# A change to a kernel

A Trainium2 kernel in Tile. Each change is traced through the code before it is run; then its result is given, and at the end why.

## The inputs

From the reference program:

~~~python
D_MODEL = 1024
BATCH = 1
SEQ = 256
DEPTH = 1
SSD_HEAD_DIM = 64
D_SSD = D_MODEL
SSD_HEADS = D_SSD // SSD_HEAD_DIM
SSD_GROUPS = 2
D_STATE = 128
CONV_W = 4
SSD_CHUNK = 128
CONV_DIM = D_SSD + 2 * SSD_GROUPS * D_STATE
DSA_HEADS = 8
DSA_HEAD_DIM = 64
D_DSA = DSA_HEADS * DSA_HEAD_DIM
D_LAT = 128
IDX_HEADS = 4
IDX_DIM = 64
TOPK_MAX = 256
Q_BLOCK = 128
MEM_LEN = 256
MEM_HEADS = 4
MEM_HEAD_DIM = 128
D_MEMG = MEM_HEADS * MEM_HEAD_DIM
D_MIX = D_SSD + D_DSA + D_MEMG
SPLIT_SIZES = (D_SSD,
               CONV_DIM,
               SSD_HEADS,
               DSA_HEADS * D_LAT,
               D_LAT,
               IDX_HEADS * IDX_DIM,
               IDX_DIM,
               IDX_HEADS,
               D_MEMG)
N_IN = sum(SPLIT_SIZES)
N_EXPERTS = 32
TOP_K = 4
D_FF = D_MODEL
SWIGLU_LIMIT = 7.0
SWIGLU_ALPHA = 1.702
EXPERT_BLOCK = 256
ALPHA = (2 * DEPTH) ** 0.25
BETA = (8 * DEPTH) ** -0.25
LN_EPS = 1e-5
RMS_EPS = 1e-6
F32 = jnp.float32
~~~

The reference program's inputs, by name, type and shape:

~~~text
x: float32 [1, 256, 1024]
mem: float32 [1, 256, 1024]
ln_in_g: float32 [1024]
ln_in_b: float32 [1024]
w_in: float32 [1, 1024, 4564]
conv_w: float32 [1, 4, 1536]
conv_b: float32 [1, 1536]
dt_bias: float32 [1, 16]
a_log: float32 [1, 16]
d_skip: float32 [1, 16]
ssd_norm_g: float32 [1, 1024]
kv_norm_g: float32 [1, 128]
w_uv: float32 [1, 8, 128, 64]
w_mem_k: float32 [1, 1024, 512]
w_mem_v: float32 [1, 1024, 512]
w_out: float32 [1, 2048, 1024]
ln1_g: float32 [1, 1024]
ln1_b: float32 [1, 1024]
router_w: float32 [1, 1024, 32]
router_b: float32 [1, 32]
w_gu: float32 [1, 32, 1024, 2048]
b_gu: float32 [1, 32, 2048]
w_down: float32 [1, 32, 1024, 1024]
b_down: float32 [1, 32, 1024]
ln2_g: float32 [1, 1024]
ln2_b: float32 [1, 1024]
~~~

## The kernel

This version passes the check below. Parts that the changes do not touch are left out, as marked.

~~~python
import math
import concourse.bass as bass
import concourse.tile as tile
from concourse import mybir
F32 = mybir.dt.float32
F32R = mybir.dt.float32r
I32 = mybir.dt.int32
AF = mybir.ActivationFunctionType
OP = mybir.AluOpType
AX = mybir.AxisListType
PSUM = bass.MemoryType.PSUM
DRAM = bass.MemoryType.DRAM
D = 1024
NE = 32
ALPHA = 2.0 ** 0.25
NEG = -3.0e38
REPL = -3.4e38
SLOTS = 64
RING = 5
RING2 = 1
NAT = ()
LOOK = 3
PRE = 6
STG = 4
TSTG = 3
# ... lines 26 to 28 left out
NKV = 452
def _bcast(ap, n, parts=128):
    return bass.AP(tensor=ap.tensor, offset=ap.offset, ap=[[0, parts], [1, n]])
def moe_layer(tc, x, mem, ln_in_g, ln_in_b, w_in, conv_w, conv_b, dt_bias, a_log, d_skip, ssd_norm_g,
              kv_norm_g, w_uv, w_mem_k, w_mem_v, w_out, ln1_g, ln1_b, router_w, router_b, w_gu, b_gu,
              w_down, b_down, ln2_g, ln2_b, out, dbg=None):
    nc = tc.nc
    V, A, T, G = nc.vector, nc.scalar, nc.tensor, nc.gpsimd
    x2, mem2, out2 = x[0], mem[0], out[0]
    def dump(name, ap):
        if dbg and name in dbg:
            nc.sync.dma_start(out=dbg[name], in_=ap)
    def mark(name):
        if dbg is not None and "marks" in dbg:
            dbg["marks"].append((nc.next_id(), name))
    def mm(o, l, r, start=True, stop=True):
        T.matmul(o, lhsT=l, rhs=r, start=start, stop=stop)
    ring = tc.alloc_tile_pool(name="ring", bufs=RING)
    pp = tc.alloc_tile_pool(name="pp", bufs=1)
    sm = tc.alloc_tile_pool(name="sm", bufs=4)
    dram = tc.alloc_tile_pool(name="dr", bufs=1, space=DRAM)
# ... lines 50 to 53 left out
    def raw_tile():
        i = count[0] % sum(n for _, n in rings)
        count[0] += 1
        for pool, n in rings:
            if i < n:
                return pool.tile([128, 2048], F32, name="raw", tag="raw", bufs=n)
            i -= n
    def fetch(srcs, kk, n):
        raw = raw_tile()
        v = raw[:, :kk * n].rearrange("p (k n) -> p k n", k=kk)
        for off, src in srcs:
            nc.sync.dma_start(out=v[:, :, off:off + src.shape[-1]], in_=src)
        return raw, kk, n
    def split(fetched):
        raw, kk, n = fetched
        pool, size, bufs = stage["s"]
        kn = size // n
        for k0 in range(0, kk, kn):
            hi = pool.tile([128, kn * n], F32R, name="whi", tag="whi", bufs=bufs, padded_shape=[128, size])
            lo = pool.tile([128, kn * n], F32R, name="wlo", tag="wlo", bufs=bufs, padded_shape=[128, size])
            src = raw[:, k0 * n:(k0 + kn) * n]
            A.copy(out=hi, in_=src)
            V.tensor_tensor(out=lo, in0=src, in1=hi.bitcast(F32), op=OP.subtract)
            for k in range(kn):
                yield k0 + k, hi[:, k * n:(k + 1) * n], lo[:, k * n:(k + 1) * n]
    def rsqrt(dst, src, scale, eps, w):
        ve = sm.tile([128, w], F32, name="rs_v", tag="rs_v")
        V.tensor_scalar(out=ve, in0=src, scalar1=scale, scalar2=eps, op0=OP.mult, op1=OP.add)
        y = sm.tile([128, w], F32, name="rs_y", tag="rs_y")
        t = sm.tile([128, w], F32, name="rs_t", tag="rs_t")
        V.tensor_scalar(out=y.bitcast(I32), in0=ve.bitcast(I32), scalar1=1, scalar2=None,
                        op0=OP.logical_shift_right)
        V.tensor_scalar(out=y.bitcast(I32), in0=y.bitcast(I32), scalar1=-1.0, scalar2=float(0x5f3759df),
                        op0=OP.mult, op1=OP.add)
        for i in range(3):
            V.tensor_tensor(out=t, in0=y, in1=y, op=OP.mult)
            V.tensor_tensor(out=t, in0=t, in1=ve, op=OP.mult)
            V.tensor_scalar(out=t, in0=t, scalar1=-0.5, scalar2=1.5, op0=OP.mult, op1=OP.add)
            V.tensor_tensor(out=dst if i == 2 else y, in0=y, in1=t, op=OP.mult)
    def layer_norm(dst, src, g, b):
        st = sm.tile([128, 2, 6], F32, name="ln_st", tag="ln_st")
        mv = sm.tile([128, 2], F32, name="ln_mv", tag="ln_mv")
        rs = sm.tile([128, 1], F32, name="ln_rs", tag="ln_rs")
        for i in range(2):
            V.bn_stats(out=st[:, i, :], in_=src[:, i * 512:(i + 1) * 512])
        V.bn_aggr(out=mv, in_=st)
        rsqrt(rs, mv[:, 1:2], 1.0, 1e-5, 1)
        V.tensor_scalar(out=dst, in0=src, scalar1=mv[:, 0:1], scalar2=rs, op0=OP.subtract, op1=OP.mult)
        V.tensor_tensor(out=dst, in0=dst, in1=g, op=OP.mult)
        V.tensor_tensor(out=dst, in0=dst, in1=b, op=OP.add)
    H = pp.tile([128, 2, D], F32, name="H")
    jp = pp.tile([128, 128], F32, name="jp")
    G.iota(jp, pattern=[[1, 128]], base=0, channel_multiplier=-1, allow_small_or_imprecise_dtypes=True)
    ident = pp.tile([128, 128], F32, name="ident")
    V.tensor_scalar(out=ident, in0=jp, scalar1=0.0, scalar2=None, op0=OP.is_equal)
    upper = pp.tile([128, 128], F32, name="upper")
    V.tensor_scalar(out=upper, in0=jp, scalar1=0.0, scalar2=None, op0=OP.is_ge)
    supper = pp.tile([128, 128], F32, name="supper")
    V.tensor_scalar(out=supper, in0=jp, scalar1=0.0, scalar2=None, op0=OP.is_gt)
    ones = pp.tile([128, 128], F32, name="ones")
    V.memset(ones, 1.0)
    fold = pp.tile([128, SLOTS], F32, name="fold")
    V.tensor_tensor(out=fold, in0=ident[:, :64], in1=ident[:, 64:], op=OP.add)
    slot = pp.tile([128, SLOTS], F32, name="slot")
    G.iota(slot, pattern=[[1, SLOTS]], base=0, channel_multiplier=0, allow_small_or_imprecise_dtypes=True)
    trunk = tc.alloc_tile_pool(name="trunk", bufs=1)
    tps = tc.alloc_tile_pool(name="tps", bufs=1, space=PSUM)
    stage["s"] = (trunk, 1024, TSTG)
    def pj(name="pj"):
        return tps.tile([128, 512], F32, name=name, tag="pj", bufs=4)
    def ms(name="ms"):
        return tps.tile([128, 512], F32, name=name, tag="ms", bufs=4)
    def t2(shape, name):
        return trunk.tile(shape, F32, name=name, tag="t2", bufs=3)
    def t4(shape, name):
        return trunk.tile(shape, F32, name=name, tag="t4", bufs=T4)
    def t8(shape, name):
        return trunk.tile(shape, F32, name=name, tag="t8", bufs=T8)
    def gvec(src):
        g = t4([128, D], "gvec")
        G.dma_start(out=g, in_=_bcast(src, D))
        return g
    mark("loads, in the order of u")
    m_t = t8([128, 2, D], "m_t")
    for mb in range(2):
# ... lines 139 to 142 left out
    chunks = {}
    def fetch_cols(name, parts):
        n = sum(w for _, _, w in parts)
        offs = [sum(p[2] for p in parts[:i]) for i in range(len(parts))]
        chunks[name] = [fetch([(o, src[:, k:k + 2, c0:c0 + w]) for o, (src, c0, w) in zip(offs, parts)], 2, n)
                        for k in range(0, 8, 2)]
    fetch_cols("mkv", [(wkv[0], 0, 512), (wkv[1], 0, 512)])
    for tb in range(2):
# ... lines 151 to 153 left out
    cvrow = trunk.tile([60, 128], F32, name="cvrow")
    G.dma_start(out=cvrow[:48], in_=conv_w[0].rearrange("j (b p) -> (j b) p", p=128))
    G.dma_start(out=cvrow[48:60], in_=conv_b[0].rearrange("(b p) -> b p", p=128))
    kvg = trunk.tile([128, 128], F32, name="kvg")
    G.dma_start(out=kvg, in_=_bcast(kv_norm_g, 128))
    dtb = trunk.tile([128, 16], F32, name="dtb")
    G.dma_start(out=dtb, in_=_bcast(dt_bias, 16))
    alg = trunk.tile([128, 16], F32, name="alg")
    G.dma_start(out=alg, in_=_bcast(a_log, 16))
    dsk = trunk.tile([128, 16], F32, name="dsk")
    G.dma_start(out=dsk, in_=_bcast(d_skip, 16))
    wuv = trunk.tile([128, 8, 64], F32, name="wuv")
    G.dma_start(out=wuv, in_=w_uv[0].rearrange("h c d -> c h d"))
    dneg = trunk.tile([128, 256], F32, name="dneg")
    G.iota(dneg, pattern=[[1, 256]], base=-128, channel_multiplier=-1, allow_small_or_imprecise_dtypes=True)
    cneg = trunk.tile([128, 256], F32, name="cneg")
    V.tensor_scalar(out=cneg, in0=dneg, scalar1=0.0, scalar2=NEG, op0=OP.is_gt, op1=OP.mult)
# ... lines 171 to 176 left out
    wo_chunks = [fetch([(0, wo[:, 2 * c:2 * c + 2, :])], 2, D) for c in wo_order]
    def proj(nm, aT, widths):
        ahi, alo = aT
        ps = [[pj() for _ in widths] for tb in range(2)]
        k = 0
        cols = [(sum(widths[:i]), w) for i, w in enumerate(widths)]
        for ch in chunks[nm]:
            for _, hi, lo in split(ch):
                for tb in range(2):
                    l, m = ahi[:, k, tb * 128:(tb + 1) * 128], alo[:, k, tb * 128:(tb + 1) * 128]
                    for j, (st, r) in enumerate(((l, hi), (l, lo), (m, hi))):
                        for i, (c0, w) in enumerate(cols):
                            mm(ps[tb][i][:, :w], st, r[:, c0:c0 + w], start=k == 0 and j == 0, stop=k == 7 and j == 2)
                k += 1
        return ps
    def transposed(src, blocks, tbs=(0, 1)):
        for tb in tbs:
            for b0 in range(0, blocks, 4):
                nb = min(4, blocks - b0)
                pv = ms("tp").rearrange("p (b t) -> p b t", t=128)
                for b in range(nb):
                    T.transpose(pv[:, b, :], src[:, tb, (b0 + b) * 128:(b0 + b + 1) * 128], ident)
                yield tb, b0, nb, pv[:, :nb, :]
    def split_T(src, hi, lo, blocks, tbs=(0, 1)):
        for tb, b0, nb, pv in transposed(src, blocks, tbs):
            ho = hi[:, b0:b0 + nb, tb * 128:(tb + 1) * 128]
            A.copy(out=ho, in_=pv)
            V.tensor_tensor(out=lo[:, b0:b0 + nb, tb * 128:(tb + 1) * 128], in0=pv, in1=ho.bitcast(F32),
                            op=OP.subtract)
    def by_feature(ps, dst, b0, eng=None):
        tok = t4([128, 2, 512], "tok")
        for tb in range(2):
            A.copy(out=tok[:, tb, :], in_=ps[tb])
        for tb, _, _, pv in transposed(tok, 4):
            V.tensor_copy(out=dst[:, b0:b0 + 4, tb * 128:(tb + 1) * 128], in_=pv)
    mark("memory keys and values; ")
    mhi = trunk.tile([128, 8, 256], F32R, name="mhi", tag="mhi")
    mlo = trunk.tile([128, 8, 256], F32R, name="mlo", tag="mlo")
    split_T(m_t, mhi, mlo, 8)
    mps_ = proj("mkv", (mhi, mlo), [512, 512])
    hhi = pp.tile([128, 8, 256], F32R, name="hhi", tag="ahi")
    hlo = pp.tile([128, 8, 256], F32R, name="hlo", tag="alo")
    for tb in range(2):
# ... lines 220 to 226 left out
        A.copy(out=vtok[:, mb, :], in_=mps_[mb][1])
    cvT = trunk.tile([128, 60], F32, name="cvT")
    pcv = ms("pcv")
    T.transpose(pcv[:, :60], cvrow, ident[:60, :60])
    A.mul(out=cvT, in_=pcv[:, :60], mul=0.5)
    mark("latent, index, dt and me")
    pkv = proj("kvqm", hT, [NKV + 16, 512])
    kvt = trunk.tile([128, 2, NKV + 16], F32, name="kvt")
    for tb in range(2):
        A.copy(out=kvt[:, tb, :], in_=pkv[tb][0][:, :NKV + 16])
    dump("kvt", kvt)
    qiT = trunk.tile([128, 2, 256], F32, name="qiT")
    kiT = trunk.tile([128, 256], F32, name="kiT")
    kid = trunk.tile([128, 2, 128], F32, name="kid")
    for tb in range(2):
        V.tensor_copy(out=kid[:, tb, 0:64], in_=kvt[:, tb, 384:448])
        V.tensor_copy(out=kid[:, tb, 64:128], in_=kvt[:, tb, 384:448])
# ... lines 244 to 247 left out
        V.tensor_copy(out=qiT[:, :, tb * 128:(tb + 1) * 128], in_=pv[:, 0:2, :])
        V.tensor_copy(out=kiT[:, tb * 128:(tb + 1) * 128], in_=pv[:, 2, :])
    mark("index scores and the sel")
    addm = {}
    for tb in range(2):
        S = 128 * (tb + 1)
# ... lines 254 to 261 left out
        sc = trunk.tile([128, 256], F32, name="sc", tag="sc", bufs=2)
        wi = kvt[:, tb, 448:452]
        V.tensor_scalar(out=sc[:, :S], in0=rl[:, 0, :S], scalar1=wi[:, 0:1], scalar2=0.0, op0=OP.mult, op1=OP.add)
# ... lines 265 to 267 left out
        V.tensor_tensor(out=sc[:, :S], in0=sc[:, :S], in1=cneg[:, d0:], op=OP.add)
        m8 = sm.tile([128, 8], F32, name="m8", tag="m8")
# ... lines 270 to 272 left out
        am = trunk.tile([128, 256], F32, name="am", tag="am", bufs=2)
        V.tensor_scalar(out=am[:, :S], in0=sc[:, :S], scalar1=REPL, scalar2=-1.0e30, op0=OP.not_equal, op1=OP.mult)
        V.tensor_tensor(out=am[:, :S], in0=am[:, :S], in1=cneg[:, d0:], op=OP.add)
        addm[tb] = am
    mark("normalised latent keys a")
    ctok = trunk.tile([128, 2, 128], F32, name="ctok")
    css = sm.tile([128, 2], F32, name="css")
    crs = sm.tile([128, 2], F32, name="crs")
    scr = t2([128, 512], "scr")
    for tb in range(2):
        V.scalar_tensor_tensor(out=scr[:, :128], in0=kvt[:, tb, 0:128], scalar=1.0, in1=kvt[:, tb, 0:128],
                               op0=OP.mult, op1=OP.mult, accum_out=css[:, tb:tb + 1])
    rsqrt(crs, css, 1.0 / 128, 1e-6, 2)
    cT = trunk.tile([128, 256], F32, name="cT")
    for tb in range(2):
        V.scalar_tensor_tensor(out=ctok[:, tb, :], in0=kvt[:, tb, 0:128], scalar=crs[:, tb:tb + 1], in1=kvg,
                               op0=OP.mult, op1=OP.mult)
        p = ms("tpc")
        T.transpose(p[:, :128], ctok[:, tb, :], ident)
        V.tensor_copy(out=cT[:, tb * 128:(tb + 1) * 128], in_=p[:, :128])
    vuv = trunk.tile([128, 2, 512], F32, name="vuv")
# ... lines 294 to 296 left out
        A.copy(out=vuv[:, sb, :], in_=p)
    mark("memory attention")
    yhi = trunk.tile([128, 8, 256], F32R, name="yhi", tag="mhi")
    ylo = trunk.tile([128, 8, 256], F32R, name="ylo", tag="mlo")
# ... lines 301 to 304 left out
    for tb in range(2):
        pm = t4([128, 4, 256], "pm")
        nm = sm.tile([128, 4], F32, name="nmm", tag="nmm")
        sme = sm.tile([128, 4], F32, name="smm", tag="smm")
        for hp in range(2):
            pv = ms("plm").rearrange("p (b t) -> p b t", t=256)
            for b in range(2):
                mm(pv[:, b, :], qmT[:, hp * 2 + b, tb * 128:(tb + 1) * 128], kT[:, hp * 2 + b, :])
            V.tensor_reduce(out=nm[:, 2 * hp:2 * hp + 2], in_=pv, axis=AX.X, op=OP.max, negate=True)
            V.tensor_scalar(out=nm[:, 2 * hp:2 * hp + 2], in0=nm[:, 2 * hp:2 * hp + 2], scalar1=sc_m, scalar2=None,
                            op0=OP.mult)
            for b in range(2):
                h = hp * 2 + b
                A.activation(out=pm[:, h, :], in_=pv[:, b, :], func=AF.Exp, scale=sc_m, bias=nm[:, h:h + 1],
                             accum_out=sme[:, h:h + 1])
        V.reciprocal(out=sme, in_=sme)
        for h in range(4):
            V.tensor_scalar(out=pm[:, h, :], in0=pm[:, h, :], scalar1=sme[:, h:h + 1], scalar2=None, op0=OP.mult)
        for mb in range(2):
            pv = ms("ptm").rearrange("p (b t) -> p b t", t=128)
# ... lines 325 to 327 left out
    for hp in range(2):
# ... lines 329 to 334 left out
        A.copy(out=ho, in_=pv)
        V.tensor_tensor(out=ylo[:, 4 + hp * 2:6 + hp * 2, :], in0=pv, in1=ho.bitcast(F32), op=OP.subtract)
    mark("dt, decay and their cumu")
    dt = trunk.tile([128, 2, 16], F32, name="dt")
    adt = trunk.tile([128, 2, 16], F32, name="adt")
    ax = trunk.tile([128, 2, 16], F32, name="ax")
    u1 = trunk.tile([128, 2, 16], F32, name="u1")
    w1 = trunk.tile([128, 2, 16], F32, name="w1")
    d1 = trunk.tile([128, 2, 16], F32, name="d1")
    q1 = trunk.tile([128, 2, 16], F32, name="q1")
    V.tensor_tensor(out=dt, in0=kvt[:, :, NKV:NKV + 16], in1=dtb[:, None, :].to_broadcast([128, 2, 16]), op=OP.add)
    V.scalar_tensor_tensor(out=ax, in0=dt, scalar=-1.0, in1=dt, op0=OP.mult, op1=OP.max)
    A.activation(out=u1, in_=ax, func=AF.Exp, scale=-1.0)
    V.tensor_scalar(out=w1, in0=u1, scalar1=1.0, scalar2=None, op0=OP.add)
    V.tensor_scalar(out=d1, in0=w1, scalar1=-1.0, scalar2=None, op0=OP.add)
    V.tensor_scalar(out=q1, in0=d1, scalar1=0.0, scalar2=None, op0=OP.is_equal)
    V.tensor_tensor(out=d1, in0=d1, in1=q1, op=OP.add)
    V.reciprocal(out=d1, in_=d1)
    V.tensor_tensor(out=d1, in0=d1, in1=u1, op=OP.mult)
    A.activation(out=w1, in_=w1, func=AF.Ln)
    V.tensor_tensor(out=w1, in0=w1, in1=d1, op=OP.mult)
    V.tensor_tensor(out=q1, in0=q1, in1=u1, op=OP.mult)
    V.tensor_tensor(out=w1, in0=w1, in1=q1, op=OP.add)
    V.scalar_tensor_tensor(out=dt, in0=dt, scalar=0.0, in1=w1, op0=OP.max, op1=OP.add)
    A.activation(out=alg, in_=alg, func=AF.Exp)
    V.scalar_tensor_tensor(out=adt, in0=dt, scalar=-1.0, in1=alg[:, None, :].to_broadcast([128, 2, 16]),
                           op0=OP.mult, op1=OP.mult)
    acum = trunk.tile([128, 2, 16], F32, name="acum")
    acT = trunk.tile([16, 2, 128], F32, name="acT")
# ... lines 364 to 366 left out
    V.tensor_copy(out=acum, in_=pc[:, 0:32].rearrange("p (c h) -> p c h", c=2))
    dec = trunk.tile([128, 16], F32, name="dec")
    V.tensor_tensor(out=dec, in0=pc[:, 32:48], in1=acum[:, 0, :], op=OP.subtract)
    A.activation(out=dec, in_=dec, func=AF.Exp)
    eac = trunk.tile([128, 16], F32, name="eac")
    A.activation(out=eac, in_=acum[:, 1, :], func=AF.Exp)
    scr_d = dram.tile([2, 16, 128], F32, name="scr_d")
# ... lines 374 to 376 left out
        V.tensor_copy(out=acT[:, c, :], in_=p[:16, :128])
# ... lines 378 to 386 left out
    def conv(ps, gx):
        xT = trunk.tile([128, 4, 259], F32, name="xT", tag="xT", bufs=2)
        V.memset(xT[:, :, 0:3], 0.0)
        tok = t4([128, 2, 512], "tok")
        for tb in range(2):
            A.copy(out=tok[:, tb, :], in_=ps[tb])
        for tb, _, _, pv in transposed(tok, 4):
# ... lines 394 to 396 left out
        for b in range(4):
            q = gx * 4 + b
            A.activation(out=xa[:, b, :], in_=xT[:, b, 0:256], func=AF.Identity, scale=cvT[:, q:q + 1],
                         bias=cvT[:, 48 + q:49 + q])
            for j in range(1, 4):
# ... lines 402 to 404 left out
        A.activation(out=th, in_=xa, func=AF.Tanh)
        V.scalar_tensor_tensor(out=xa, in0=th, scalar=1.0, in1=xa, op0=OP.add, op1=OP.mult)
        return xa
    def xs_tokens(xa, gx):
        for tb in range(2):
            p = ms("pxs")
            for b in range(4):
                T.transpose(p[:, b * 128:(b + 1) * 128], xa[:, b, tb * 128:(tb + 1) * 128], ident)
            A.copy(out=xs[:, tb, gx * 512:gx * 512 + 512], in_=p)
    pbx = proj("bcx", hT, [512, 512])
    bc = trunk.tile([128, 4, 256], F32, name="bc")
    xab = conv([pbx[0][0], pbx[1][0]], 2)
    V.tensor_copy(out=bc, in_=xab)
    xs_tokens(conv([pbx[0][1], pbx[1][1]], 0), 0)
    mark("sparse attention")
    def dsa(tb):
        S = 128 * (tb + 1)
        d0 = 256 - S
        py = ms("pyd")
        yv = py.rearrange("p (b t) -> p b t", t=128)
        for hg in range(2):
            lgt = t4([128, 4, 256], "lgt")
            for hp in range(2):
                pv = ms("plg").rearrange("p (b t) -> p b t", t=256)
                for b in range(2):
# ... lines 430 to 432 left out
                    bh = trunk.tile([128, 256], F32, name="bh", tag="sc", bufs=2)
# ... lines 434 to 437 left out
            nm = sm.tile([128, 4], F32, name="nm", tag="nm")
            sme = sm.tile([128, 4], F32, name="sme", tag="sme")
            V.tensor_reduce(out=nm, in_=lgt[:, :, :S], axis=AX.X, op=OP.max, negate=True)
            for i in range(4):
                A.activation(out=lgt[:, i, :S], in_=lgt[:, i, :S], func=AF.Exp, bias=nm[:, i:i + 1],
                             accum_out=sme[:, i:i + 1])
            V.reciprocal(out=sme, in_=sme)
            for i in range(4):
                V.tensor_scalar(out=lgt[:, i, :S], in0=lgt[:, i, :S], scalar1=sme[:, i:i + 1], scalar2=None,
                                op0=OP.mult)
            pT = t4([128, 4, 2, 128], "pT")
# ... lines 449 to 459 left out
        A.copy(out=ho, in_=yv)
        V.tensor_tensor(out=ylo[:, 0:4, tb * 128:(tb + 1) * 128], in0=yv, in1=ho.bitcast(F32), op=OP.subtract)
# ... lines 462 to 467 left out
    def gate_z(ps, gz):
        for tb in range(2):
            th = t2([128, 512], "thz")
            A.activation(out=th, in_=ps[tb], func=AF.Tanh, scale=0.5)
            V.scalar_tensor_tensor(out=ssz[:, tb, gz * 512:(gz + 1) * 512], in0=th, scalar=1.0, in1=ps[tb],
                                   op0=OP.add, op1=OP.mult)
# ... lines 474 to 477 left out
    for tb in range(2):
        V.tensor_tensor(out=h8(xdt[:, tb, :]), in0=h8(xs[:, tb, :]), in1=dt[:, tb, :, None].to_broadcast([128, 16, 64]),
                        op=OP.mult)
    btok = trunk.tile([128, 2, 128], F32, name="btok")
# ... lines 482 to 484 left out
    A.copy(out=btok.rearrange("p g n -> p (g n)"), in_=p[:, :256])
    xde = t4([128, D], "xde")
    V.tensor_tensor(out=h8(xde), in0=h8(xdt[:, 0, :]), in1=dec[:, :, None].to_broadcast([128, 16, 64]), op=OP.mult)
    stt = t4([128, D], "stt")
    for g in range(2):
        p = ms("pst")
        mm(p, btok[:, g, :], xde[:, g * 512:(g + 1) * 512])
        A.copy(out=stt[:, g * 512:(g + 1) * 512], in_=p)
    for tb in range(2):
        V.tensor_tensor(out=h8(xs[:, tb, :]), in0=h8(xs[:, tb, :]), in1=dsk[:, :, None].to_broadcast([128, 16, 64]),
                        op=OP.mult)
    sng = gvec(ssd_norm_g)
    shi = pp.tile([128, 8, 256], F32R, name="shi", tag="ahi")
    slo = pp.tile([128, 8, 256], F32R, name="slo", tag="alo")
    for c in range(2):
# ... lines 500 to 503 left out
        cbm = trunk.tile([128, 2, 128], F32, name="cbm", tag="cbm", bufs=2)
        V.tensor_tensor(out=cbm, in0=pcb[:, :256].rearrange("p (g l) -> p g l", g=2),
                        in1=upper[:, None, :].to_broadcast([128, 2, 128]), op=OP.mult)
        lt = t8([128, 16, 128], "LT")
        G.dma_start(out=lt.rearrange("p h l -> p (h l)"), in_=_bcast(scr_d[c], 2048))
# ... lines 509 to 511 left out
        A.activation(out=lt, in_=lt, func=AF.Exp)
        y = xs[:, c, :]
        for g in range(2):
            cs = slice(g * 512, g * 512 + 512)
            V.tensor_tensor(out=lt[:, g * 8:g * 8 + 8, :], in0=lt[:, g * 8:g * 8 + 8, :],
                            in1=cbm[:, g, None, :].to_broadcast([128, 8, 128]), op=OP.mult)
            if c == 1:
                po = ms("pyo")
                mm(po, bc[:, 2 + g, ts], stt[:, cs])
                yo = t2([128, 512], "yo")
                V.tensor_tensor(out=h8(yo), in0=h8(po),
                                in1=eac[:, g * 8:g * 8 + 8, None].to_broadcast([128, 8, 64]), op=OP.mult)
                V.tensor_tensor(out=y[:, cs], in0=y[:, cs], in1=yo, op=OP.add)
            py = ms("pys")
# ... lines 526 to 529 left out
        ss = sm.tile([128, 2], F32, name="ss", tag="ss")
        rs = sm.tile([128, 2], F32, name="rs", tag="rs")
# ... lines 532 to 547 left out
    ops = [[pj("po"), pj("po")] for _ in range(2)]
    for i, c in enumerate(wo_order):
        for kk, hi, lo in split(wo_chunks[i]):
            k = 2 * c + kk
            for tb in range(2):
                ts = slice(tb * 128, tb * 128 + 128)
                ah = shi[:, k, ts] if k < 8 else yhi[:, k - 8, ts]
                al = slo[:, k, ts] if k < 8 else ylo[:, k - 8, ts]
                first, last = i == 0 and kk == 0, i == 7 and kk == 1
                for j, (st, r) in enumerate(((ah, hi), (ah, lo), (al, hi))):
                    for hf in range(2):
                        mm(ops[tb][hf], st, r[:, hf * 512:(hf + 1) * 512], start=first and j == 0, stop=last and j == 2)
    l1g, l1b = gvec(ln1_g), gvec(ln1_b)
    for tb in range(2):
        for hf in range(2):
            cs = slice(hf * 512, hf * 512 + 512)
            V.scalar_tensor_tensor(out=H[:, tb, cs], in0=H[:, tb, cs], scalar=ALPHA, in1=ops[tb][hf],
                                   op0=OP.mult, op1=OP.add)
        layer_norm(H[:, tb, :], H[:, tb, :], l1g, l1b)
# ... lines 567 to 570 left out
    mo = tc.alloc_tile_pool(name="mo", bufs=1)
    mps = tc.alloc_tile_pool(name="mps", bufs=1, space=PSUM)
    def mp(name="mp"):
        return mps.tile([128, 512], F32, name=name, tag="mp", bufs=4)
    h1hi = pp.tile([128, 2, D], F32R, name="h1hi", tag="ahi")
    h1lo = pp.tile([128, 2, D], F32R, name="h1lo", tag="alo")
    rw = mo.tile([128, 8, NE], F32, name="rw")
    G.dma_start(out=rw, in_=router_w[0].rearrange("(k p) e -> p k e", p=128))
    rb = mo.tile([128, NE], F32, name="rb")
    G.dma_start(out=rb, in_=_bcast(router_b, NE))
    bd = mo.tile([NE, D], F32, name="bd", tag="ye", bufs=3)
    G.dma_start(out=bd, in_=b_down[0])
    bgr = mo.tile([NE, 2 * D], F32, name="bgr", tag="xg", bufs=2)
    G.dma_start(out=bgr, in_=b_gu[0])
    bgT = mo.tile([128, 16, NE], F32, name="bgT")
# ... lines 586 to 590 left out
        A.copy(out=bgT[:, q * 8:q * 8 + 8, :], in_=pv[:, :, :NE])
    sel = mo.tile([128, 2, NE], F32, name="sel")
    gate = mo.tile([128, 2, NE], F32, name="gate")
    posm = mo.tile([128, 2, NE], F32, name="posm")
    for tb in range(2):
        A.copy(out=h1hi[:, tb, :], in_=H[:, tb, :])
        V.tensor_tensor(out=h1lo[:, tb, :], in0=H[:, tb, :], in1=h1hi[:, tb, :].bitcast(F32), op=OP.subtract)
        hT1 = mo.tile([128, 8, 128], F32, name="hT1", tag="ps", bufs=2)
# ... lines 599 to 607 left out
        lg = mo.tile([128, 40], F32, name="lg", tag="lg", bufs=2)
        lr = mo.tile([128, 40], F32, name="lr", tag="lr", bufs=2)
        V.memset(lg[:, NE:], NEG)
        V.tensor_tensor(out=lg[:, :NE], in0=pl[:, :NE], in1=rb, op=OP.add)
        m8 = sm.tile([128, 8], F32, name="m8", tag="m8")
        V.max(out=m8, in_=lg[:, :NE])
        nm = sm.tile([128, 1], F32, name="nmr", tag="nmr")
        V.tensor_scalar(out=nm, in0=m8[:, 0:1], scalar1=-1.0, scalar2=None, op0=OP.mult)
        V.memset(m8[:, 4:8], NEG)
        V.match_replace(out=lr, in_to_replace=m8, in_values=lg, imm_value=REPL)
        V.tensor_scalar(out=sel[:, tb, :], in0=lr[:, :NE], scalar1=REPL, scalar2=None, op0=OP.is_equal)
        A.activation(out=lg[:, :NE], in_=lg[:, :NE], func=AF.Exp, bias=nm)
        gs = sm.tile([128, 1], F32, name="gs", tag="gs")
        V.scalar_tensor_tensor(out=gate[:, tb, :], in0=lg[:, :NE], scalar=1.0, in1=sel[:, tb, :],
                               op0=OP.mult, op1=OP.mult, accum_out=gs)
        V.reciprocal(out=gs, in_=gs)
        V.tensor_scalar(out=gate[:, tb, :], in0=gate[:, tb, :], scalar1=gs, scalar2=None, op0=OP.mult)
    dump("gate", gate)
    for tb in range(2):
        p = mp("ppos")
        if tb:
            mm(p[:, :NE], ones, sel[:, 0, :], start=True, stop=False)
        mm(p[:, :NE], supper, sel[:, tb, :], start=tb == 0, stop=True)
        V.scalar_tensor_tensor(out=posm[:, tb, :], in0=p[:, :NE], scalar=1.0, in1=sel[:, tb, :],
                               op0=OP.add, op1=OP.mult)
        V.tensor_scalar(out=posm[:, tb, :], in0=posm[:, tb, :], scalar1=-1.0, scalar2=None, op0=OP.add)
    dump("posm", posm)
    mark("tokens of the fullest ex")
    pcn = mp("pcn")
    for tb in range(2):
        mm(pcn[0:1, :NE], ones[:, 0:1], sel[:, tb, :], start=tb == 0, stop=tb == 1)
    cnt = sm.tile([1, 1], F32, name="cnt")
    cnti = sm.tile([1, 1], I32, name="cnti")
    V.tensor_reduce(out=cnt, in_=pcn[0:1, :NE], axis=AX.X, op=OP.max)
    V.tensor_copy(out=cnti, in_=cnt)
    mark("running sum starts from ")
    for tb in range(2):
        p = mp("pgt")
        T.transpose(p[:NE, :128], gate[:, tb, :], ident)
        gT = mo.tile([NE, 128], F32, name="gT", tag="gT", bufs=2)
        V.tensor_copy(out=gT, in_=p[:NE, :128])
        for hf in range(2):
            p = mp("pbd")
            cs = slice(hf * 512, hf * 512 + 512)
            mm(p, gT, bd[:, cs])
            V.scalar_tensor_tensor(out=H[:, tb, cs], in0=H[:, tb, cs], scalar=ALPHA, in1=p, op0=OP.mult, op1=OP.add)
    def one_hot(pos):
        n = pos.shape[2]
        oh = mo.tile([128, 2, 2, SLOTS], F32R, name="oh", tag="oh", bufs=2)
        for tb in range(2):
            V.tensor_tensor(out=oh[:, tb, :n, :], in0=slot[:, None, :].to_broadcast([128, n, SLOTS]),
                            in1=pos[:, tb, :, None].to_broadcast([128, n, SLOTS]), op=OP.is_equal)
        return oh
    def new_xg():
        return mo.tile([128, 2, 8, 2, SLOTS], F32R, name="xg", tag="xg", bufs=2)
    def gather(oh, xg, n, j):
        mark("gather")
        pv = mp("pg")[:, :256].rearrange("p (l e s) -> p l e s", l=2, e=2)
        for l, src in enumerate((h1hi, h1lo)):
            for tb in range(2):
                mm(pv[:, l, :n, :], src[:, tb, j * 128:(j + 1) * 128], oh[:, tb, :n, :], start=tb == 0, stop=tb == 1)
        yield
        mark("gather")
        A.copy(out=xg[:, :n, j, :, :], in_=pv[:, :, :n, :].rearrange("p l e s -> p e l s"))
    def gather_back(oh, e, gcol, res):
        mark("gback")
        ohd = mo.tile([128, 2, 2, SLOTS], F32, name="ohd", tag="ohd", bufs=2)
        for r in range(2):
            A.copy(out=ohd[:, :, r, :], in_=oh[:, :, e, :].bitcast(F32))
        yield
        mark("gback")
        pt = mp("pt")
        oht = mo.tile([128, 257], F32, name="oht", tag="oht", bufs=3)
        for tb in range(2):
            T.transpose(pt[:, tb * 128:(tb + 1) * 128], ohd[:, tb].rearrange("p r s -> p (r s)"), ident)
        for tb in range(2):
            mm(pt[:, 256:257], ohd[:, tb].rearrange("p r s -> p (r s)"), gcol(tb), start=tb == 0, stop=tb == 1)
        yield
        mark("gback")
        A.copy(out=oht, in_=pt[:, :257])
        res.append(oht)
    def gu_fetch(w, half, ci):
        v = w.rearrange("(k p) (c n) -> p k c n", p=128, c=2)
        raw = raw_tile()
        rv = raw.rearrange("p (k c n) -> p k c n", k=2, c=2)
        for c in range(2):
            nc.sync.dma_start(out=rv[:, :, c, :], in_=v[:, 2 * ci:2 * ci + 2, c, half * 512:(half + 1) * 512])
        return raw, 2, 1024
    def down_fetch(w, ci):
        return fetch([(0, w.rearrange("(k p) n -> p k n", p=128)[:, 2 * ci:2 * ci + 2, :])], 2, D)
    def weighted(P, stat, ci, parts):
        for kk, *ws in parts:
            k = ci * 2 + kk
            l = stat(k).rearrange("p l s -> p (l s)")
            for i, w in enumerate(ws):
                for c in range(2):
                    mm(P[:, c * 512:(c + 1) * 512], l if len(ws) == 2 else l.bitcast(F32), w[:, c * 512:(c + 1) * 512],
                       start=k == 0 and i == 0, stop=k == 7 and i == len(ws) - 1)
    def whole(ch):
        raw, kk, n = ch
        return [(k, raw[:, k * n:(k + 1) * n]) for k in range(kk)]
    def new_P():
        return mps.tile([128, 1024], F32, name="P", tag="P", bufs=2)
    def new_aT():
        return mo.tile([128, 8, 2, SLOTS], F32R, name="aT", tag="aT", bufs=2)
    def act(P, bcol, aT, half):
        mark("evac")
        ps = mo.tile([128, 1024], F32, name="ps", tag="ps", bufs=2)
        A.copy(out=ps, in_=P)
        yield
        mark("act")
        gv = mp("gu").rearrange("p (f s) -> p f s", s=SLOTS)
        for f in range(8):
            mm(gv[:, f, :], ps[:, f * 128:(f + 1) * 128], fold)
        yield
        mark("act")
        gb = mo.tile([128, 8, SLOTS], F32, name="gb", tag="gb", bufs=2)
        V.tensor_tensor(out=gb.rearrange("p (c f) s -> p c f s", c=2), in0=gv.rearrange("p (c f) s -> p c f s", c=2),
                        in1=bcol(half).to_broadcast([128, 2, 4, SLOTS]), op=OP.add)
        V.tensor_scalar(out=gb[:, 0:4], in0=gb[:, 0:4], scalar1=7.0, scalar2=None, op0=OP.min)
        V.tensor_scalar(out=gb[:, 4:8], in0=gb[:, 4:8], scalar1=7.0, scalar2=-7.0, op0=OP.min, op1=OP.max)
        sg = mo.tile([128, 4, SLOTS], F32, name="sg", tag="sg", bufs=2)
        A.activation(out=sg, in_=gb[:, 0:4], func=AF.Sigmoid, scale=1.702)
        yield
        mark("act")
        V.tensor_tensor(out=sg, in0=sg, in1=gb[:, 0:4], op=OP.mult)
        V.scalar_tensor_tensor(out=sg, in0=gb[:, 4:8], scalar=1.0, in1=sg, op0=OP.add, op1=OP.mult)
        ho = aT[:, half * 4:half * 4 + 4, 0, :]
        A.copy(out=ho, in_=sg)
        yield
        mark("act")
        V.tensor_tensor(out=aT[:, half * 4:half * 4 + 4, 1, :], in0=sg, in1=ho.bitcast(F32), op=OP.subtract)
    def scaled(Q, oht):
        mark("ye")
        ye = mo.tile([128, D], F32, name="ye", tag="ye", bufs=3)
        A.mul(out=ye, in_=Q, mul=oht[:, 256:257])
        return ye
    def scatter(items, tb, hf):
        mark("scat")
        cs = slice(hf * 512, hf * 512 + 512)
        p = mp("psc")
        for i, (oht, ye) in enumerate(items):
            mm(p, oht[:, tb * 128:(tb + 1) * 128], ye[:, cs], start=i == 0, stop=i == len(items) - 1)
        yield
        mark("scat")
        V.tensor_tensor(out=H[:, tb, cs], in0=H[:, tb, cs], in1=p, op=OP.add)
    def finish(*gens):
        for g in gens:
            for _ in g:
                pass
    def chain(*gens):
        for g in gens:
            yield from g
    bcol = lambda e: (lambda h: bgT.rearrange("p (c f) e -> p c f e", c=2)[:, :, h * 4:h * 4 + 4, e:e + 1])
    rings.append((mo, RING2))
    count[0] = 0
    stage["s"] = (mo, 2048, STG)
    order = []
    for e in range(NE + 1):
        if e < NE:
            order += [("a", e, ci) for ci in range(4)]
        if e:
            order += [("d", e - 1, ci) for ci in range(4)]
        if e < NE:
            order += [("b", e, ci) for ci in range(4)]
    oh, xg, aT, Pt, back, ye, parts, raws = {}, {}, {}, {}, {}, {}, {}, {}
    active = []
    def get(i):
        if i < len(order):
            ph, e, ci = order[i]
            raws[i] = down_fetch(w_down[0, e], ci) if ph == "d" else gu_fetch(w_gu[0, e], "ab".index(ph), ci)
    def ready(i):
        if i < len(order):
            mark("W")
            ch = raws.pop(i)
            parts[i] = whole(ch) if (order[i][0], order[i][2]) in NAT else list(split(ch))
    def advance():
        for g in list(active):
            if next(g, active) is active:
                active.remove(g)
    oh[0], xg[0] = one_hot(posm[:, :, 0:2]), new_xg()
    with tc.manual_schedule():
        for i in range(LOOK + PRE):
            get(i)
        for i in range(LOOK):
            ready(i)
        finish(*[gather(oh[0], xg[0], 2, j) for j in range(8)])
        for i, (ph, e, ci) in enumerate(order):
            get(i + LOOK + PRE)
            ready(i + LOOK)
            p, b = divmod(e, 2)
            while i == len(order) - 4 and active:
                advance()
            if ci == 0:
                Pt[ph] = new_P()
                if ph == "a":
                    aT[e] = new_aT()
            mark("W")
            stat = (lambda k: aT[e][:, k]) if ph == "d" else (lambda k: xg[p][:, b, k])
            weighted(Pt[ph], stat, ci, parts.pop(i))
            if ph == "a" and ci == 0 and b == 1 and p + 1 < NE // 2:
                oh[p + 1], xg[p + 1] = one_hot(posm[:, :, 2 * p + 2:2 * p + 4]), new_xg()
                active.append(chain(*[gather(oh[p + 1], xg[p + 1], 2, j) for j in range(8)]))
            if ci == 3 and ph != "d":
                active.append(act(Pt[ph], bcol(e), aT[e], "ab".index(ph)))
            if ph == "b" and ci == 0:
                back[e] = []
                active.append(gather_back(oh[p], b, lambda tb, e=e: gate[:, tb, e:e + 1], back[e]))
            if ph == "d" and ci == 3:
                ye[e] = (back[e][0], scaled(Pt[ph], back[e][0]))
                if b == 1:
                    both = [ye.pop(e - 1), ye.pop(e)]
                    active.append(chain(*[scatter(both, tb, hf) for tb in range(2) for hf in range(2)]))
            advance()
        while active:
            advance()
    mark("experts with more than S")
    over = nc.values_load(cnti[0:1, 0:1], min_val=0, max_val=256)
    with tc.If(over > SLOTS):
        pos_d = dram.tile([128, 2, NE], F32, name="pos_d")
        gate_d = dram.tile([128, 2, NE], F32, name="gate_d")
        bg_d = dram.tile([128, 16, NE], F32, name="bg_d")
        nc.sync.dma_start(out=pos_d, in_=posm)
        nc.sync.dma_start(out=gate_d, in_=gate)
        nc.sync.dma_start(out=bg_d, in_=bgT)
        with tc.For_i(0, NE) as ev:
            es = bass.ds(ev, 1)
            pos_e = mo.tile([128, 2, 1], F32, name="pos_e", tag="pos_e")
            gate_e = mo.tile([128, 2, 1], F32, name="gate_e", tag="gate_e")
            bg_e = mo.tile([128, 16, 1], F32, name="bg_e", tag="bg_e")
# ... lines 838 to 842 left out
            for blk in range(1, 256 // SLOTS):
                V.tensor_scalar(out=pos_e, in0=pos_e, scalar1=-float(SLOTS), scalar2=None, op0=OP.add)
                oh_e, xg_e, aT_e, back_e = one_hot(pos_e), new_xg(), new_aT(), []
                finish(*[gather(oh_e, xg_e, 1, j) for j in range(8)])
                finish(gather_back(oh_e, 0, lambda tb: gate_e[:, tb, :], back_e))
                for half in range(2):
                    P = new_P()
                    for ci in range(4):
                        weighted(P, lambda k: xg_e[:, 0, k], ci, split(gu_fetch(wg_e, half, ci)))
                    finish(act(P, lambda h: bg_e.rearrange("p (c f) e -> p c f e", c=2)[:, :, h * 4:h * 4 + 4, :],
                               aT_e, half))
                P = new_P()
                for ci in range(4):
                    weighted(P, lambda k: aT_e[:, k], ci, split(down_fetch(wd_e, ci)))
                ye_e = scaled(P, back_e[0])
                finish(*[scatter([(back_e[0], ye_e)], tb, hf) for tb in range(2) for hf in range(2)])
    mark("final norm")
    l2 = []
    for src in (ln2_g, ln2_b):
        g = mo.tile([128, D], F32, name="l2", tag="ps", bufs=2)
        G.dma_start(out=g, in_=_bcast(src, D))
        l2.append(g)
    for tb in range(2):
        layer_norm(H[:, tb, :], H[:, tb, :], l2[0], l2[1])
# ... lines 867 to 873 left out
_INS = ['x', 'mem', 'ln_in_g', 'ln_in_b', 'w_in', 'conv_w', 'conv_b', 'dt_bias', 'a_log', 'd_skip', 'ssd_norm_g',
        'kv_norm_g', 'w_uv', 'w_mem_k', 'w_mem_v', 'w_out', 'ln1_g', 'ln1_b', 'router_w', 'router_b', 'w_gu', 'b_gu',
        'w_down', 'b_down', 'ln2_g', 'ln2_b']
_OUTS = [((1, 256, 1024), 'float32')]
def kernel(**inputs):
    import numpy as _np
    import concourse.bacc as _bacc
    import concourse.tile as _tile
    from concourse import mybir as _mybir
    from concourse.bass_utils import run_bass_kernel_spmd as _run
    nc = _bacc.Bacc("TRN2", target_bir_lowering=False, num_devices=1)
    arrays, args = {}, []
    for name in _INS:
        a = _np.ascontiguousarray(inputs[name])
        arrays[f"in_{name}_dram"] = a
        args.append(nc.dram_tensor(f"in_{name}_dram", a.shape, _mybir.dt.from_np(a.dtype), kind="ExternalInput").ap())
    for i, (shape, dtype) in enumerate(_OUTS):
        dt = _mybir.dt.from_np(_np.dtype(dtype))
        args.append(nc.dram_tensor(f"out_{i}_dram", shape, dt, kind="ExternalOutput").ap())
    with _tile.TileContext(nc) as tc:
        moe_layer(tc, *args)
    r = _run(nc, [arrays], core_ids=[0])
    got = tuple(r.results[0][f"out_{i}_dram"] for i in range(len(_OUTS)))
    return got[0]
~~~

## The check

Each version is built for the chip and then run in the instruction-level simulator with its race detector on. The run must end, and the outputs must be finite and agree with the reference within bounds. A version can fail by a data race, a semaphore race, a deadlock, NaN or inf, wrong values, a read of memory that it has not written, or a refusal by the build. The simulator fills memory that was never written with NaN and refuses most reads of bytes that still belong to an earlier tile. Tile gives a tile its slot at its first write; tiles of one tag take their slots in the order in which the code first writes them, while other ready work may be reordered; a deadlock over slots is found when the kernel is built.

## Change 1, to the kernel above

~~~diff
--- before.py
+++ after.py
@@ -64,7 +64,7 @@
         for off, src in srcs:
             nc.sync.dma_start(out=v[:, :, off:off + src.shape[-1]], in_=src)
         return raw, kk, n
-    def split(fetched):
+    def split(fetched, pause=False):
         raw, kk, n = fetched
         pool, size, bufs = stage["s"]
         kn = size // n
@@ -73,6 +73,8 @@
             lo = pool.tile([128, kn * n], F32R, name="wlo", tag="wlo", bufs=bufs, padded_shape=[128, size])
             src = raw[:, k0 * n:(k0 + kn) * n]
             A.copy(out=hi, in_=src)
+            if pause:
+                yield
             V.tensor_tensor(out=lo, in0=src, in1=hi.bitcast(F32), op=OP.subtract)
             for k in range(kn):
                 yield k0 + k, hi[:, k * n:(k + 1) * n], lo[:, k * n:(k + 1) * n]
@@ -661,20 +663,22 @@
     def new_xg():
         return mo.tile([128, 2, 8, 2, SLOTS], F32R, name="xg", tag="xg", bufs=2)
     def gather(oh, xg, n, j):
+        yield "T"
         mark("gather")
         pv = mp("pg")[:, :256].rearrange("p (l e s) -> p l e s", l=2, e=2)
         for l, src in enumerate((h1hi, h1lo)):
             for tb in range(2):
                 mm(pv[:, l, :n, :], src[:, tb, j * 128:(j + 1) * 128], oh[:, tb, :n, :], start=tb == 0, stop=tb == 1)
-        yield
+        yield "A"
         mark("gather")
         A.copy(out=xg[:, :n, j, :, :], in_=pv[:, :, :n, :].rearrange("p l e s -> p e l s"))
     def gather_back(oh, e, gcol, res):
+        yield "A"
         mark("gback")
         ohd = mo.tile([128, 2, 2, SLOTS], F32, name="ohd", tag="ohd", bufs=2)
         for r in range(2):
             A.copy(out=ohd[:, :, r, :], in_=oh[:, :, e, :].bitcast(F32))
-        yield
+        yield "T"
         mark("gback")
         pt = mp("pt")
         oht = mo.tile([128, 257], F32, name="oht", tag="oht", bufs=3)
@@ -682,7 +686,7 @@
             T.transpose(pt[:, tb * 128:(tb + 1) * 128], ohd[:, tb].rearrange("p r s -> p (r s)"), ident)
         for tb in range(2):
             mm(pt[:, 256:257], ohd[:, tb].rearrange("p r s -> p (r s)"), gcol(tb), start=tb == 0, stop=tb == 1)
-        yield
+        yield "A"
         mark("gback")
         A.copy(out=oht, in_=pt[:, :257])
         res.append(oht)
@@ -711,53 +715,57 @@
     def new_aT():
         return mo.tile([128, 8, 2, SLOTS], F32R, name="aT", tag="aT", bufs=2)
     def act(P, bcol, aT, half):
+        yield "A"
         mark("evac")
         ps = mo.tile([128, 1024], F32, name="ps", tag="ps", bufs=2)
         A.copy(out=ps, in_=P)
-        yield
+        yield "T"
         mark("act")
         gv = mp("gu").rearrange("p (f s) -> p f s", s=SLOTS)
         for f in range(8):
             mm(gv[:, f, :], ps[:, f * 128:(f + 1) * 128], fold)
-        yield
+        yield "V"
         mark("act")
         gb = mo.tile([128, 8, SLOTS], F32, name="gb", tag="gb", bufs=2)
         V.tensor_tensor(out=gb.rearrange("p (c f) s -> p c f s", c=2), in0=gv.rearrange("p (c f) s -> p c f s", c=2),
                         in1=bcol(half).to_broadcast([128, 2, 4, SLOTS]), op=OP.add)
         V.tensor_scalar(out=gb[:, 0:4], in0=gb[:, 0:4], scalar1=7.0, scalar2=None, op0=OP.min)
         V.tensor_scalar(out=gb[:, 4:8], in0=gb[:, 4:8], scalar1=7.0, scalar2=-7.0, op0=OP.min, op1=OP.max)
+        yield "A"
+        mark("act")
         sg = mo.tile([128, 4, SLOTS], F32, name="sg", tag="sg", bufs=2)
         A.activation(out=sg, in_=gb[:, 0:4], func=AF.Sigmoid, scale=1.702)
-        yield
+        yield "V"
         mark("act")
         V.tensor_tensor(out=sg, in0=sg, in1=gb[:, 0:4], op=OP.mult)
         V.scalar_tensor_tensor(out=sg, in0=gb[:, 4:8], scalar=1.0, in1=sg, op0=OP.add, op1=OP.mult)
+        yield "A"
+        mark("act")
         ho = aT[:, half * 4:half * 4 + 4, 0, :]
         A.copy(out=ho, in_=sg)
-        yield
+        yield "V"
         mark("act")
         V.tensor_tensor(out=aT[:, half * 4:half * 4 + 4, 1, :], in0=sg, in1=ho.bitcast(F32), op=OP.subtract)
-    def scaled(Q, oht):
+    def scale(Q, oht, res):
+        yield "A"
         mark("ye")
         ye = mo.tile([128, D], F32, name="ye", tag="ye", bufs=3)
-        A.mul(out=ye, in_=Q, mul=oht[:, 256:257])
-        return ye
+        A.mul(out=ye, in_=Q, mul=oht[0][:, 256:257])
+        res.append((oht[0], ye))
     def scatter(items, tb, hf):
+        yield "T"
         mark("scat")
         cs = slice(hf * 512, hf * 512 + 512)
         p = mp("psc")
         for i, (oht, ye) in enumerate(items):
             mm(p, oht[:, tb * 128:(tb + 1) * 128], ye[:, cs], start=i == 0, stop=i == len(items) - 1)
-        yield
+        yield "V"
         mark("scat")
         V.tensor_tensor(out=H[:, tb, cs], in0=H[:, tb, cs], in1=p, op=OP.add)
     def finish(*gens):
         for g in gens:
             for _ in g:
                 pass
-    def chain(*gens):
-        for g in gens:
-            yield from g
     bcol = lambda e: (lambda h: bgT.rearrange("p (c f) e -> p c f e", c=2)[:, :, h * 4:h * 4 + 4, e:e + 1])
     rings.append((mo, RING2))
     count[0] = 0
@@ -770,6 +778,10 @@
             order += [("d", e - 1, ci) for ci in range(4)]
         if e < NE:
             order += [("b", e, ci) for ci in range(4)]
+    at = {k: i for i, k in enumerate(order)}
+    plan = {}
+    def start(i, g):
+        plan.setdefault(i, []).append(g)
     oh, xg, aT, Pt, back, ye, parts, raws = {}, {}, {}, {}, {}, {}, {}, {}
     active = []
     def get(i):
@@ -777,27 +789,57 @@
             ph, e, ci = order[i]
             raws[i] = down_fetch(w_down[0, e], ci) if ph == "d" else gu_fetch(w_gu[0, e], "ab".index(ph), ci)
     def ready(i):
-        if i < len(order):
-            mark("W")
-            ch = raws.pop(i)
-            parts[i] = whole(ch) if (order[i][0], order[i][2]) in NAT else list(split(ch))
-    def advance():
-        for g in list(active):
-            if next(g, active) is active:
-                active.remove(g)
-    oh[0], xg[0] = one_hot(posm[:, :, 0:2]), new_xg()
+        mark("W")
+        native = i >= len(order) or (order[i][0], order[i][2]) in NAT
+        if native:
+            step("A")
+            step("V")
+            if i < len(order):
+                parts[i] = whole(raws.pop(i))
+            return
+        ch = split(raws.pop(i), pause=True)
+        next(ch)
+        step("A")
+        step("V")
+        mark("W")
+        parts[i] = list(ch)
+    def step(eng):
+        for t in list(active):
+            if t[1] == eng and not t[2]:
+                t[1], t[2] = next(t[0], None), True
+                if t[1] is None:
+                    active.remove(t)
+    def begin(i):
+        for t in active:
+            t[2] = False
+        for g in plan.pop(i, []):
+            active.append([g, next(g), False])
+    def prepare(p):
+        oh[p] = one_hot(posm[:, :, 2 * p:2 * p + 2])
+        xg[p] = new_xg()
+    prepare(0)
     with tc.manual_schedule():
         for i in range(LOOK + PRE):
             get(i)
         for i in range(LOOK):
             ready(i)
-        finish(*[gather(oh[0], xg[0], 2, j) for j in range(8)])
+        for j in range(8):
+            start(j, gather(oh[0], xg[0], 2, j))
+        for j in range(10):
+            begin(j)
+            step("A")
+            step("T")
         for i, (ph, e, ci) in enumerate(order):
+            p, b = divmod(e, 2)
+            tail = i == len(order) - 4
+            begin(i)
+            while tail and active:
+                step("A")
+                step("V")
+                step("T")
+                begin(-1)
             get(i + LOOK + PRE)
             ready(i + LOOK)
-            p, b = divmod(e, 2)
-            while i == len(order) - 4 and active:
-                advance()
             if ci == 0:
                 Pt[ph] = new_P()
                 if ph == "a":
@@ -805,22 +847,28 @@
             mark("W")
             stat = (lambda k: aT[e][:, k]) if ph == "d" else (lambda k: xg[p][:, b, k])
             weighted(Pt[ph], stat, ci, parts.pop(i))
+            step("T")
             if ph == "a" and ci == 0 and b == 1 and p + 1 < NE // 2:
-                oh[p + 1], xg[p + 1] = one_hot(posm[:, :, 2 * p + 2:2 * p + 4]), new_xg()
-                active.append(chain(*[gather(oh[p + 1], xg[p + 1], 2, j) for j in range(8)]))
+                prepare(p + 1)
+                for j in range(8):
+                    start(i + 2 + j, gather(oh[p + 1], xg[p + 1], 2, j))
             if ci == 3 and ph != "d":
-                active.append(act(Pt[ph], bcol(e), aT[e], "ab".index(ph)))
+                start(i + 1, act(Pt[ph], bcol(e), aT[e], "ab".index(ph)))
             if ph == "b" and ci == 0:
                 back[e] = []
-                active.append(gather_back(oh[p], b, lambda tb, e=e: gate[:, tb, e:e + 1], back[e]))
+                start(i + 1, gather_back(oh[p], b, lambda tb, e=e: gate[:, tb, e:e + 1], back[e]))
             if ph == "d" and ci == 3:
-                ye[e] = (back[e][0], scaled(Pt[ph], back[e][0]))
+                if b == 0:
+                    ye[p] = []
+                start(i + 1, scale(Pt[ph], back[e], ye[p]))
                 if b == 1:
-                    both = [ye.pop(e - 1), ye.pop(e)]
-                    active.append(chain(*[scatter(both, tb, hf) for tb in range(2) for hf in range(2)]))
-            advance()
-        while active:
-            advance()
+                    for q in range(4):
+                        start(i + 2 + q, scatter(ye[p], q // 2, q % 2))
+        for i in range(len(order), len(order) + 12):
+            begin(i)
+            step("A")
+            step("V")
+            step("T")
     mark("experts with more than S")
     over = nc.values_load(cnti[0:1, 0:1], min_val=0, max_val=256)
     with tc.If(over > SLOTS):
@@ -854,8 +902,9 @@
                 P = new_P()
                 for ci in range(4):
                     weighted(P, lambda k: aT_e[:, k], ci, split(down_fetch(wd_e, ci)))
-                ye_e = scaled(P, back_e[0])
-                finish(*[scatter([(back_e[0], ye_e)], tb, hf) for tb in range(2) for hf in range(2)])
+                ye_e = []
+                finish(scale(P, back_e, ye_e))
+                finish(*[scatter(ye_e, tb, hf) for tb in range(2) for hf in range(2)])
     mark("final norm")
     l2 = []
     for src in (ln2_g, ln2_b):
~~~

### Trace

1. Hunks in diff order.
- `split` gains `pause`: one extra bare `yield` between the `whi` copy and the `wlo` subtraction. Tags whi and wlo.
- `gather`, `gather_back`, `act` and `scatter` now yield an engine letter before each stage. Tags mp, ohd, oht, ps, gb, sg; tiles aT, xg, H.
- `scaled` becomes the generator `scale`, appending `(oht, ye)` to a list. Tag ye, PSUM P.
- `chain` goes; `at`, `plan`, `start` arrive (host side only).
- `ready`, `step`, `begin`, `prepare` replace `advance`. Tags oh, xg.
- The startup gathers run through `begin(j)` for j 0..9; the main loop, tail drain and epilogue are rewritten.
- The overflow path calls `finish(scale(P, back_e, ye_e))`.

2. Does the paused `split` keep its result shape? Size is 2048 and n is 1024, so kn = 2, kk = 2, one outer trip. `next(ch)` runs the copy and takes the bare yield; `list(ch)` then runs the subtraction and gives two triples. `weighted` unpacks `kk, *ws`, so two weights each. Other callers leave `pause` False. Overflow passes remain unchanged.

3. What is the order within a trip? `begin(i)` clears `t[2]`, then `ready(i + LOOK)` emits hi, A-steps, V-steps, lo; then `weighted`, then `step("T")`. Because `t[2]` is set after one step, each generator moves one stage a trip. `next(g)` in `begin` executes nothing but the first yield. `active.remove(t)` compares lists whose first item is a distinct generator, so the right entry leaves.

4. Indices: a0 is 0-3, b0 4-7, a1 8-11, d0 12-15, b1 16-19, a2 20-23, d1 24-27; d31 is 380-383, length 384.

5. Is aT complete when the d phase reads it? `act` has seven stages: A, T, V, A, V, A, V. For a0 it starts at 4 and ends at 10; for b0 it starts at 8 and ends at 14. d0 reads k 0-3 at trips 12 and 13, k 4-7 at 14 and 15. At trip 14 the final V stage is in `ready`, before `weighted`. Middle: b1 ends at 19, stages 20..26; d1 with ci = 2 is trip 26, same margin. The write precedes the read in the code by exactly one place, and Tile then adds the wait.

6. Last expert: b31 ends at 379, and its act starts at 380, where d31 starts too. The `while tail and active` loop runs all seven stages before `weighted`, with `begin(-1)` clearing flags and adding nothing. All planned work up to 380 has entered. It ends, as each round steps every generator whose letter is A, V or T.

7. Does xg arrive in time? Startup: gather j has T at j, A at j+1; j = 7 ends in `begin(8)`, and ten rounds are run. Middle: `prepare(1)` at trip 8, T at 10..17, A at 11..18; a2 reads at 20. Last: `p + 1 < NE // 2` stops at p+1 = 15. First write of xg[2], at trip 35, needs xg[0], last read in b1 at 19. Free by then.

8. Does oh rotate safely over 2? oh[2] is written at trip 32. oh[0] has its last reader in `gather_back` for e = 1, first stage at trip 17. Settled.

9. gather_back: b0 ci 0 is trip 4, stages at 5, 6, 7, so `back[0]` is filled at 7. `scale` for d0 runs at 16 and reads `oht[0]` then, not at creation. oht slots, 3: oht3 is written at 43 and takes oht0's slot; oht0's last reader is the scatter of pair 0, T at 29..32. That slot is released earlier.

10. ye: ye0 at 16, ye1 at 28, scatters T at 29..32 and V at 30..33. The list `ye[p]` holds both entries by 29, since A at 28 precedes. ye3 comes at 52, long after ye0's readers. The end: `scale` for 31 at 384, scatters T at 385..388, V at 386..389; the epilogue covers 384..395. All H additions are emitted before the final norm.

11. Could PSUM slots deadlock? mp has 4 one-bank slots. Every mp tile is written in a T step of trip k and read in the A or V step of trip k+1, which comes before that trip's T steps. At most one gather, act, gather_back and scatter write in a trip, so at most 4 are open. Startup has one T per round, with step A first. P has 2 slots: phase n is evacuated in trip 0 of phase n+1 (act stage 1 or `scale`), before phase n+2's first matmul. For example P of d0 (ends 15) is read at 16, and a2 takes its slot at 20. No cycle.

12. Do the staging rings tie an engine to later work? whi has 4 slots: hi(i+3) needs the matmuls of i-1, which stand one trip earlier on T. Raw has RING + RING2 = 6: get(i+9) takes the slot of raw i+3, read by `ready(i + 3)` on A and V just after; only the sync queue waits, and A and V need raws of earlier fetches. The tail drain before `ready(383)` uses no raw. A waits for T of earlier trips, V for A of this trip, T for lo already emitted. Nothing looks forward.

13. Small tags, 2 slots each: ps is written at 4, 8, 12, 20 and read by T one trip later. gb for b0 is written at 10 and last read at 12; the next gb but one comes at 22. sg likewise: for a0 it is written at 7, last read at 10, and the third sg is at 15. ohd is written and read within two trips, twelve apart. Clear.

14. Engines and operands: no operation is new; `A.mul` still reads PSUM P with a [128,1] oht scalar, and GpSimd touches no PSUM. The Trainium skill's PSUM page says two engines on one bank and quadrant collide; here P and mp readers are ordered behind their writers as dependencies of one tile, and two live tiles occupy different banks.

15. Names: `oht[0][:, 256:257]` needs a list; the main call passes `back[e]` and the overflow call passes `back_e`, both lists. `scatter(ye_e, ...)` takes the list of one pair. `chain` has no remaining printed caller; left-out lines 838 to 842 cannot be checked. `native` past the end still runs both steps without popping.

16. Weighing: no fault follows from any step. The riskiest access is the `aT` lo half at trip 26 against d1 ci 2; it is closed by `step("V")` in `ready` standing before `weighted(...)`. The forecast is a pass.

Verdict before the run: it passes the check (chance of passing: 93 in 100).

### Result

The version passed the check.

## Why change 1 passed

A near version read memory that it had not written, or went out of bounds:

~~~text
RuntimeError: Attempt to read data for sbuf tensor aT_10686 (id: 1820) accessed memory that's potentially conflicting with
  - aT_10150 (line 716, 
~~~

From that version to this one:

~~~diff
--- before.py
+++ after.py
@@ -833,10 +833,10 @@
             p, b = divmod(e, 2)
             tail = i == len(order) - 4
+            begin(i)
             while tail and active:
-                begin(-1)
                 step("A")
                 step("V")
                 step("T")
-            begin(i)
+                begin(-1)
             get(i + LOOK + PRE)
             ready(i + LOOK)
~~~

The tightest place is the last expert. `act` needs seven stages, one per trip, between the end of its `b` phase and the reads of `aT` at k 4-7. For experts 0 to 30 four more `a` trips stand in between (b1 ends at 19, stages 20-26, k 4-7 read from 26). Expert 31 has none: b31 ends at 379, its act is planned for 380, and d31 starts at 380. Only the drain `while tail and active` covers this, and it moves only what is already in `active`. Here `begin(i)` stands above it, so all seven stages run before `weighted`; `begin(-1)` at the end of each round clears the flags.

In the near version `begin(i)` stood below the loop, so the act entered after the drain. It would then step A at 380, T at 381, V at 382 and write its first `aT` half at 385, while trip 382 reads k 4. The message fits: a read of `aT_10686` met bytes of the earlier tile `aT_10150`, of a tag with two buffers; that these are experts 31 and 29 is likely, not named. Only the order of the code puts the reader after the writer; the message reports a read placed before its write.

On a chip. No chip run of this version is shown, and a pass in the simulator leaves that open.

The trace in hindsight. The forecast was right. Step 6 decided it: the drain "runs all seven stages before `weighted`", and "All planned work up to 380 has entered" is exactly what `begin(i)` above the loop secures and the near version lacked. Step 16 names trip 26 of d1 as riskiest; that margin is thin but holds, while the near version's fault lay at the tail of step 6. Step 15 left lines 838 to 842 open, and the pass settles that doubt for the build and the simulator only. The ring, slot and epilogue counts of steps 9 to 13 recount correctly.

To carry over. Where a software pipeline enters work from a plan and drains it before the last phase, check that the work planned for the drain's own trip has entered before the drain loop, and count its stages against the first read.
